# A change to a kernel

A Trainium2 kernel in raw Bass. Each change is traced through the code before it is run; then its result is given, and at the end why.

## The inputs

From the reference program:

~~~python
D_MODEL = 1024
BATCH = 1
SEQ = 512
DEPTH = 2
GRID_W = 64
CTX_LEN = 256
EPS = 1e-6
F32 = jnp.float32
N_EVEN = (DEPTH + 1) // 2
N_ODD = DEPTH // 2
SSD_HEADS = 16
SSD_HEAD_DIM = 64
SSD_INNER = SSD_HEADS * SSD_HEAD_DIM
SSD_GROUPS = 2
SSD_R = SSD_HEADS // SSD_GROUPS
SSD_STATE = 128
SSD_BC = SSD_GROUPS * SSD_STATE
SSD_CHUNK = 128
DT_MIN = 1e-3
DT_MAX = 1e-1
MLSTM_HEADS = 4
MLSTM_QK_DIM = 128
MLSTM_V_DIM = 256
MLSTM_QK = MLSTM_HEADS * MLSTM_QK_DIM
MLSTM_INNER = MLSTM_HEADS * MLSTM_V_DIM
MLSTM_CHUNK = 128
CONV_K = 3
CONV_CH = SSD_INNER + 2 * SSD_BC + 2 * MLSTM_QK
CONV_SPLITS = (SSD_INNER, SSD_BC, SSD_BC, MLSTM_QK, MLSTM_QK)
EVEN_SPLITS = (CONV_CH, SSD_INNER, MLSTM_INNER, MLSTM_INNER, 2 * SSD_HEADS, 2 * MLSTM_HEADS, 2 * MLSTM_HEADS)
EVEN_PROJ = sum(EVEN_SPLITS)
EVEN_MIX = SSD_INNER + MLSTM_INNER
ATT_HEAD_DIM = 64
SWA_HEADS = 8
SWA_KV_HEADS = 2
DENSE_HEADS = 8
DENSE_KV_HEADS = 2
WINDOW = 128
BLOCK = 128
ROPE_THETA = 10000.0
N_GROUPS = 4
~~~

The reference program's inputs, by name, type and shape:

~~~text
x: float32 [1, 512, 1024]
c: float32 [1, 1024]
ctx: float32 [1, 256, 1024]
c_ctx: float32 [1024]
ada_w: float32 [2, 1024, 6144]
ada_b: float32 [2, 6144]
norm1_w: float32 [2, 1024]
norm2_w: float32 [2, 1024]
ev_w_in: float32 [1, 1024, 5680]
ev_conv_w: float32 [1, 3, 2560]
ev_conv_b: float32 [1, 2560]
ev_dt_bias: float32 [1, 2, 16]
ev_a_log: float32 [1, 2, 16]
ev_d_skip: float32 [1, 16]
ev_ssd_norm_w: float32 [1, 1024]
ev_ig_bias: float32 [1, 2, 4]
ev_fg_bias: float32 [1, 2, 4]
ev_mlstm_norm_w: float32 [1, 1024]
ev_w_out: float32 [1, 2048, 1024]
od_w_in: float32 [1, 1024, 1536]
od_sink: float32 [1, 8]
od_q_norm_w: float32 [1, 64]
od_k_norm_w: float32 [1, 64]
od_w_out: float32 [1, 1024, 1024]
moe_w_group: float32 [2, 1024, 4]
moe_w_expert: float32 [2, 1024, 16]
moe_w_gate: float32 [2, 4, 4, 1024, 256]
moe_w_up: float32 [2, 4, 4, 1024, 256]
moe_w_down: float32 [2, 4, 4, 256, 1024]
final_norm_w: float32 [1024]
~~~

## The kernel

This version passes the check below. Parts that the changes do not touch are left out, as marked.

~~~python
from contextlib import ExitStack
import numpy as np
import concourse.bass as bass
from concourse import mybir
from concourse.alu_op_type import AluOpType as ALU
F32 = mybir.dt.float32
BF16 = mybir.dt.bfloat16
I32 = mybir.dt.int32
ACT = mybir.ActivationFunctionType
AX = mybir.AxisListType
P = 128
D = 1024
# ... lines 13 to 16 left out
NT = TOK // P
CT = CTX // P
# ... lines 19 to 34 left out
class Chain:
    def __init__(self, eng, sem):
        self.eng, self.sem, self.base, self.n = eng, sem, 0, 0
# ... lines 38 to 50 left out
class Kit:
    def __init__(self, nc, A, out, stack):
        self.nc, self.A, self.out, self.stack = nc, A, out, stack
        self.nsem, self.sems, self.names = 0, [], []
        self.consts = self.keep("consts", [P, NCONST])
        self.pcol = self.keep("pcol", [P, NCOL])
        self.mcol = self.keep("mcol", [P, 2, DEPTH, 2, KD])
        self.scale1 = self.keep("scale1", [P, 2, DEPTH, KD])
        self.ccol = self.keep("ccol", [P, KD, 32])
# ... lines 60 to 71 left out
    def keep(self, name, shape, dt=F32):
        return self.stack.enter_context(self.nc.sbuf_tensor(name, shape, dt))
# ... lines 74 to 87 left out
        S = lambda n: kit.sem("fr_" + n)
# ... lines 89 to 258 left out
def begin_in_even(kit, scope):
    w_in = kit.A["ev_w_in"][0].rearrange("(k p) n -> p k n", p=P)
    kit.w_tail = scope.enter_context(kit.nc.sbuf_tensor("ie_w_tail", [P, KD, TAILW], F32))
    kit.mixed = scope.enter_context(kit.nc.sbuf_tensor("ie_mixed", [P, 3 * KH * TH], F32))
    high = kit.room[:, GATE_COLS * TOK:]
    kit.w_conv = [high[:, h * KD * 2 * P:(h + 1) * KD * 2 * P].rearrange("p (k n) -> p k n", k=KD) for h in range(2)]
    kit.ada_acc1 = high[:, 2 * KD * 2 * P:2 * KD * 2 * P + ADA_W]
    kit.tail_clear, kit.tail_loaded = kit.sem("ie_tail_clear"), kit.sem("ie_tail_loaded")
    kit.w_loaded = [kit.sem(f"ie_w_loaded{h}") for h in range(2)]
    def clear_first(nc):
        nc.gpsimd.memset(kit.w_tail[:, :, :], 0.0).then_inc(kit.tail_clear, 1)
    def load_first(sp):
        sp.wait_ge(kit.tail_clear, 1)
        for at, src, n in ((0, 0, NDT), (32, NDT, NML), (64, NDT + NML, NML)):
            sp.dma_start(kit.w_tail[:, :, at:at + n], w_in[:, :, TAIL0 + src:TAIL0 + src + n]).then_inc(kit.tail_loaded, 16)
        for h in range(2):
            sp.dma_start(kit.w_conv[h][:, :, :], w_in[:, :, h * 2 * P:(h + 1) * 2 * P]).then_inc(kit.w_loaded[h], 16)
    kit.clear_first, kit.load_first = clear_first, load_first
def phase_in_even(kit):
# ... lines 278 to 283 left out
    CLEARS = PAIRS // 2
# ... lines 285 to 295 left out
    with ExitStack() as st:
# ... lines 297 to 323 left out
        LEAST = PLACES[0].passes
        y_rows = kit.y.rearrange("(c p) (h x) -> p c h x", p=P, h=8)
        SHARE = (kit.y.shape[0] // P - LEAST) // (CLEARS - 1)
        at = [LEAST - 1] + [LEAST + i * SHARE for i in range(1, CLEARS)]
# ... lines 328 to 336 left out
        S = lambda n: kit.sem("ie_" + n)
# ... lines 338 to 343 left out
        kit.mod_stored = mod_stored = kit.sem("mod_stored")
# ... lines 345 to 356 left out
        kit.z_stored = z_stored = [S(f"z_stored{s}") for s in range(4)]
        kit.z_all = 16 * ZBLOCKS
# ... lines 359 to 364 left out
        def times_stored(places, q):
            return 16 * len([i for i in places if i <= q and i % 2 == q % 2])
# ... lines 367 to 404 left out
        def gates(dve, V, ch):
            TT, TS, STT, SCAN = V.tensor_tensor, V.tensor_scalar, V.scalar_tensor_tensor, V.tensor_tensor_scan
# ... lines 407 to 409 left out
            def pick(dst, f, b, mf, mb):
                ch(TS(dst, f, mf, None, ALU.mult))
                ch(STT(dst, b, mb, dst, ALU.mult, ALU.add))
# ... lines 413 to 418 left out
            STT(r["e"][:, :], r["x"][:, :], -1.0, r["x"][:, :], ALU.mult, ALU.min)
            STT(g["e"][:, :], g["x"][:, :], -1.0, g["x"][:, :], ALU.mult, ALU.min).then_inc(act_needs, 1)
# ... lines 421 to 439 left out
            ch(STT(r["dt"][:, :], r["x"][:, :], 0.0, r["ln"][:, :], ALU.max, ALU.add))
            ch(TS(r["da"][:, :], r["dt"][:, :], sc["na"][:, :], -1.0, ALU.mult, ALU.mult))
            ch(STT(g["lf"][:, :], g["x"][:, :], 0.0, g["ln"][:, :], ALU.min, ALU.subtract))
# ... lines 443 to 516 left out
        def _(sp):
# ... lines 518 to 524 left out
            for q in range(2, PAIRS):
# ... lines 526 to 528 left out
                for s in range(4):
                    sp.dma_start(y_rows[:, at[i - 1]:at[i], 4 * h + s, :], zeros.unsqueeze(1).to_broadcast([P, at[i] - at[i - 1], BANK // 4])).then_inc(y_cleared, 16)
# ... lines 531 to 688 left out
        def _(pool):
# ... lines 690 to 710 left out
            def given(q, gated, plain):
                z = q - PAIRS
                return (gated, GATED.index(z) + 1) if z in GATED else (plain, q + 1)
# ... lines 714 to 842 left out
        def _(dve):
            V = nc.vector
            TT, TS = V.tensor_tensor, V.tensor_scalar
# ... lines 846 to 995 left out
def begin_recurrent(kit, scope):
    after = kit.room5[:, 2 * (NT + 1) * D:RING * SLOT]
    kit.room, kit.beside = after[:, 0:20 * TOK], after[:, 20 * TOK:20 * TOK + 2 * BANK]
    at = 0
    def part(*shape):
        nonlocal at
        n = int(np.prod(shape))
        at += n
        flat = kit.room[:, at - n:at]
# ... lines 1005 to 1007 left out
    kit.rc_tiles = {n: [] for n, _shape in shapes}
# ... lines 1009 to 1011 left out
    kit.rc_loaded = {n: [kit.sem(f"rc_{n}_loaded{d}") for d in range(2)] for n in kit.rc_tiles}
# ... lines 1013 to 1022 left out
def phase_recurrent(kit):
    nc, consts = kit.nc, kit.consts
    HD, MV = SSD_HEADS * SSD_P, ML_HEADS * ML_V
# ... lines 1026 to 1034 left out
    with ExitStack() as st:
# ... lines 1036 to 1049 left out
        S = lambda n: kit.sem("rc_" + n)
# ... lines 1051 to 1059 left out
        y_last, kit.wr_loaded = S("y_last"), S("wr_loaded")
        first_skip, first_gated, first_squared, first_mean, first_root = (
            S(n) for n in ("first_skip", "first_gated", "first_squared", "first_mean", "first_root"))
        kit.first_loaded = first_loaded = S("first_loaded")
# ... lines 1064 to 1189 left out
        def _(act):
# ... lines 1191 to 1220 left out
            def square(row, groups, at):
                w = HD // groups
                for g in range(groups):
                    last = ACTV(kit.hacc[:, NT, g * w:(g + 1) * w], row[:, g * w:(g + 1) * w], ACT.Square, accum_out=kit.oss[:, at + g:at + g + 1])
                last.then_inc(first_squared, 1)
                act.wait_ge(first_squared, 1 if at else 2)
# ... lines 1227 to 1313 left out
        def _(dve):
            V = nc.vector
            TT, STT = V.tensor_tensor, V.scalar_tensor_tensor
            heads = lambda x: x.rearrange("p (h x) -> p h x", x=SSD_P)
            def mask_scores(n):
# ... lines 1319 to 1322 left out
                STT(qk, qk, float(ML_QK) ** -0.5, mask.unsqueeze(1).to_broadcast([P, ML_HEADS, P]), ALU.mult, ALU.mult).then_inc(cbm_ready, 1)
# ... lines 1324 to 1342 left out
            def invert(n):
# ... lines 1344 to 1347 left out
                STT(den[d][:, :], ps_n[:, :, ML_V], -1.0, den[d][:, :], ALU.mult, ALU.max).then_inc(den_ready, 1)
# ... lines 1349 to 1365 left out
            def keep_c(n):
# ... lines 1367 to 1373 left out
                else:
                    if n == 2:
                        dve.wait_ge(decays_loaded, 32)
                    for h in range(ML_HEADS):
                        last = STT(cst[d][:, h, :], cst[d][:, h, :], sdb[:, 4 * d + h, T:T + 1], ps_n[:, h, 0:NV1], ALU.mult, ALU.add)
# ... lines 1379 to 1381 left out
            for n in range(NS):
# ... lines 1383 to 1387 left out
                if n == NS - 1:
                    dve.wait_ge(first_root, 1)
                    for row, groups, at in ((FIRST_Y, SSD_GROUPS, 0), (FIRST_H, ML_HEADS, SSD_GROUPS)):
                        w = HD // groups
                        for g in range(groups):
                            V.tensor_scalar(row[:, g * w:(g + 1) * w], row[:, g * w:(g + 1) * w], kit.ors[:, at + g:at + g + 1], None, ALU.mult)
# ... lines 1394 to 1415 left out
def phase_out(kit, layer, sources, w_out, K, h_out):
# ... lines 1417 to 1422 left out
    tiles = [(src, t, s, tile0 + t) for s, (src, tile0, n, cond) in enumerate(sources) for t in range(n)]
    count = len(tiles)
    PIECE = 2
    begin_weights(kit, layer)
    with ExitStack() as st:
# ... lines 1428 to 1449 left out
        strips = kit.tokS[:, 3, :] if even else small[:, 536:536 + P]
# ... lines 1451 to 1457 left out
        S = lambda n: kit.sem(f"po{layer}_" + n)
# ... lines 1459 to 1466 left out
        kit.t_stored = t_stored
# ... lines 1468 to 1478 left out
        yrow = lambda n: kit.yacc[:, tiles[n][3], :]
        hrow = lambda n: kit.hacc[:, tiles[n][3], :]
        @block.sync
        def _(sp):
            if even:
                w_view = w_out.rearrange("(k p) n -> p k n", p=P)
            def load_in(n):
                T = tiles[n][3]
# ... lines 1487 to 1492 left out
            def load_h(n):
                src, t, s, T = tiles[n]
# ... lines 1495 to 1518 left out
        def _(pool):
# ... lines 1520 to 1539 left out
            def store(n):
                rows_T = slice(tiles[n][3] * P, (tiles[n][3] + 1) * P)
# ... lines 1542 to 1561 left out
        def _(act):
# ... lines 1563 to 1589 left out
            def take_strips(n):
# ... lines 1591 to 1593 left out
                nc.scalar.copy(strips, ps_s[:, 0:P]).then_inc(strips_out, 1)
# ... lines 1595 to 1629 left out
        def _(dve):
            V = nc.vector
            TT, TS, STT = V.tensor_tensor, V.tensor_scalar, V.scalar_tensor_tensor
# ... lines 1633 to 1639 left out
            def scale(n, sums):
# ... lines 1641 to 1647 left out
                for g in range(NG_M):
                    cols = slice(g * W_M, (g + 1) * W_M)
                    last = STT(hrow(n)[:, cols], hrow(n)[:, cols], rs[:, 2 + g:3 + g], zo[:, 1, cols], ALU.mult, ALU.mult)
# ... lines 1651 to 1656 left out
            def gates(n, c):
                s = tiles[n][2]
# ... lines 1659 to 1669 left out
            def norm(n):
                s = tiles[n][2]
                if n == 0 or tiles[n - 1][2] != s:
                    dve.wait_ge(mod_loaded[s], 48 if s == 0 else 32)
                    STT(sc2[s][:, :], sc2[s][:, :], 1.0, w2[:, :], ALU.add, ALU.mult).then_inc(s2_ready[s], 1)
# ... lines 1675 to 1679 left out
                STT(n1[:, :], h[n % 2][:, :], r2[:, n:n + 1], sc2[s][:, :], ALU.mult, ALU.mult).then_inc(tm_ready, 1)
# ... lines 1681 to 1683 left out
            def fold_router():
# ... lines 1685 to 1689 left out
                for s in range(len(sources)):
                    scale, add = vcol[:, 1 + 2 * s, :], vcol[:, 2 + 2 * s, :]
                    ch(STT(scale, scale, 1.0, vcol[:, 0, :], ALU.add, ALU.mult))
# ... lines 1693 to 1701 left out
            def take_logits(n):
                s = tiles[n][2]
                dve.wait_ge(logits_done, n + 1)
                dve.wait_ge(r2_ready, n + 1)
                STT(kit.logits[:, n, :], ps_r[:, 0:20], r2[:, n:n + 1], shift[:, s, :], ALU.mult, ALU.add).then_inc(logits_out, 1)
# ... lines 1707 to 1739 left out
        def _(pe):
# ... lines 1741 to 1781 left out
                    last = nc.tensor.transpose(ps_t[:, KD + k, :], h[n % 2][:, k * P:(k + 1) * P], consts[:, 0:P])
                last.then_inc(t_turned, 1)
            def turn_columns():
                pe.wait_ge(cols_loaded, 16 * NV)
                nc.tensor.transpose(ps_r[:, 32:32 + NV * KD], vec[:, :], consts[0:NV * KD, 0:NV * KD]).then_inc(cols_turned, 1)
            def sum_shift():
                pe.wait_ge(part_ready, 1)
                nc.tensor.matmul(ps_r[:, BANK - 20 * len(sources):BANK], consts[:, C_ONE:C_ONE + P], part[:, :, :].rearrange("p s n -> p (s n)"),
                                 start=True, stop=True).then_inc(part_summed, 1)
            def logits(n):
                pe.wait_ge(tT_ready, n + 1)
                s = tiles[n][2]
                pe.wait_ge(wrs_ready, s + 1)
                if n == 0:
                    pe.wait_ge(cols_out, 2)
                else:
                    pe.wait_ge(strips_out, n)
                for k in range(KD):
                    j = k % 4
                    last = nc.tensor.matmul(ps_s[32 * j:32 * j + 32, 0:P], wrs[s][:, k, :], tT[:, k, :], start=(k < 4), stop=(k >= 4))
                last.then_inc(strips_done, 1)
            def fold_logits(n):
                pe.wait_ge(strips_out, n + 1)
                if n:
                    pe.wait_ge(logits_out, n)
                nc.tensor.matmul(ps_r[:, 0:20], strips, fold, start=True, stop=True).then_inc(logits_done, 1)
            if even:
                turn(0)
            for n in range(count):
                if not even:
                    product(n, 0)
                    if n >= 2:
                        fold_logits(n - 2)
                    if n:
                        turn_t(n - 1)
                    if n == 1:
                        sum_shift()
                    product(n, 1)
                    if n == 0:
                        turn_columns()
                    else:
                        logits(n - 1)
                elif n and n + 1 < count:
                    product(n, 0)
                    if n == 2:
                        sum_shift()
                    elif n > 2:
                        logits(n - 2)
                    turn(n + 1)
                    if n > 2:
                        fold_logits(n - 2)
                    product(n, 1)
                    if n == 2:
                        logits(0)
                    turn_t(n - 1)
                    if n == 2:
                        fold_logits(0)
                elif n == 0:
                    first_product()
                    turn_columns()
                    turn(1)
                else:
                    product(n, 0)
                    logits(n - 2)
                    turn_t(n - 1)
                    fold_logits(n - 2)
                    product(n, 1)
                    logits(n - 1)
            fold_logits(count - 2)
            turn_t(count - 1)
            logits(count - 1)
            fold_logits(count - 1)
NGRP, EPG, FF = 4, 4, 256
NEXP = NGRP * EPG
LANE = 32
LANES = P // LANE
# ... lines 1858 to 1865 stand in the diff
        self.first = {q: self.items.index(q) // LANES for q in order}
        self.last = {q: (len(self.items) - 1 - self.items[::-1].index(q)) // LANES for q in order}
        self.base = [LANE * self.items.index(q) if strips[q] else 0 for q in range(NEXP)]
        at = len([q for q in order if self.first[q] < self.passes - 1])
        turns = order[:at] + [NEXP] + order[at:]
        assert RING <= at and len(order) - at < RING and set(order[at:]) <= set(self.items[-LANES:])
        self.slot = {q: ring[i % RING] for i, q in enumerate(turns)}
        self.nth = {q: i // RING + 1 for i, q in enumerate(turns)}
        self.before = {q: turns[i - RING] if i >= RING else None for i, q in enumerate(turns)}
        self.whole = self.slot[NEXP]
        self.times = [len([q for q in order if self.slot[q] == s]) for s in range(RING)]
        self.ends = [max(self.last[q] for q in order if self.slot[q] == s) for s in range(RING)]
        free = [(self.last[turns[i - RING]] + part * 1.5, i, part) for i in range(RING, len(turns)) for part in range(2)]
        self.loads = [(turns[i], part) for _at, i, part in sorted(free) if (turns[i], part) != (NEXP, 0)]
        rows, price, most = tiles * P * 2, sorted(LANE * n + 1 for n in strips), 0
        price = [c for c in price if c < P]
        while price and rows >= price[0]:
            rows, most, price = rows - price[0], most + 1, price[1:]
# ... lines 1884 to 1891 stand in the diff
NCK = MAXCH + 1
NMORE = 2 * NT
R_TIE, R_PART, R_TILE, R_NUM, R_EDGE = 0, 4, 5, 5 + 2 * NT, 5 + 2 * NT + NEXP
R_ROW = R_EDGE + NCK + 1
NROUTE = R_ROW + P
NPLACE = DEPTH * 3 * NEXP
def host_route():
    r = np.zeros((P, NROUTE + NPLACE), np.float32)
    r[:, R_TIE:R_TIE + 4] = [4, 3, 2, 1]
    r[:, R_PART] = np.arange(P)
    r[:, R_TILE:R_TILE + 2 * NT] = np.arange(2 * NT) // 2
    r[:, R_NUM:R_NUM + NEXP] = np.arange(NEXP)
    r[:, R_EDGE:R_EDGE + NCK + 1] = P * np.arange(NCK + 1)
# ... lines 1905 to 1911 stand in the diff
def route_stage(kit, layer, tile0, N, st, ps_one, ps_two):
    nc, consts = kit.nc, kit.consts
    NQ, NE = 2 * N, NCK + 1
    places = PLACES[layer]
    sb = lambda n, s, d=F32: st.enter_context(nc.sbuf_tensor(f"rt{layer}_{n}", s, d))
    tab, strict_b, ones_b = kit.tab, kit.strict_b, kit.ones_b
    top, tot, pg, m1, m2, e2 = (sb(n, [P, N, 1]) for n in ("top", "tot", "pg", "m1", "m2", "e2"))
    tie, ohg, ex, sel, oh1, oh2, rest = (sb(n, [P, N, 4]) for n in ("tie", "ohg", "ex", "sel", "oh1", "oh2", "rest"))
    prod = sb("prod", [P, N, 4, 4])
    full = [sb(f"full{a}", [P, N, NEXP]) for a in range(2)]
    slots = sb("slots", [P, N, NEXP])
    both = sb("both", [P, N, NEXP], BF16)
    cnt, key, place, more, end, shift, ones16, ident = (sb(n, [P, NEXP]) for n in ("cnt", "key", "place", "more", "end", "shift", "ones16", "ident"))
    over = sb("over", [P, NEXP, NMORE])
    above, at_place, by_place = sb("above", [P, NEXP, NEXP]), sb("at_place", [P, NEXP, NEXP]), sb("by_place", [P, NEXP, NEXP])
    looked, limits = sb("looked", [P, 2, NEXP, NEXP]), sb("limits", [P, 2, NEXP])
    beyond = sb("beyond", [P, N, NEXP])
    cmp, cexp = sb("cmp", [P, MAXGEN, NEXP]), sb("cexp", [P, MAXGEN])
    LATE = LATE_TILES[layer]
    keep, above_it, within = sb("keep", [P, LATE, 2]), sb("above_it", [P, LATE, 2]), sb("within", [P, LATE, 2])
    posm, late_hot = sb("posm", [P, LATE, 2]), sb("late_hot", [P, LATE, 2, P])
    kit.late_hot = late_hot
    posf, reach, row = sb("posf", [P, N, 2]), sb("reach", [P, NQ]), sb("row", [P, NQ])
    past = sb("past", [P, NQ, NE])
    row_hot, ids = sb("row_hot", [P, NQ, P], BF16), sb("ids", [P, NQ, 2, NE], BF16)
    sums, split = sb("sums", [P, 2, NE]), sb("split", [P, 2, NCK])
    ps_rank, ps_tot, ps_first = ps_one[:, 0:N * NEXP], ps_one[:, N * NEXP:(N + 1) * NEXP], ps_two[:, BANK - 2:BANK]
    ps_list = ps_two
    first, key0, hot0, ids0 = sb("first", [P, 2]), sb("key0", [P, N]), sb("hot0", [P, N, P], BF16), sb("ids0", [P, N, 2], BF16)
    S = lambda n: kit.sem(f"rt{layer}_" + n)
    exp_asked, exp_given, chosen, counted, spread, placed, given, listed = (
        S(n) for n in ("exp_asked", "exp_given", "chosen", "counted", "spread", "placed", "given", "listed"))
    slots_ready, named, chain_v = S("slots_ready"), S("named"), S("chain_v")
    given_act = S("given_act")
    ids0_ready, hot0_ready, first_listed, first_ready, planned, weighed = (
        S(n) for n in ("ids0_ready", "hot0_ready", "first_listed", "first_ready", "planned", "weighed"))
    kit.planned, kit.weighed = planned, weighed
    def sync(sp):
        for tiles_stored in kit.t_stored:
            sp.wait_ge(tiles_stored, 16 * (N // 2))
        for piece in range(EARLY[layer], 3 * places.fixed):
            load_early(kit, sp, layer, piece)
        sp.wait_ge(named, 1)
        for i, q in enumerate(places.order[:RING]):
            if i == 3:
                for rows_loaded in kit.x_loaded:
                    sp.wait_ge(rows_loaded, 16)
                if layer:
                    kit.load_final_row(sp)
            if q >= places.fixed:
                e = sp.value_load(kit.plan[0:1, q:q + 1], min_val=0, max_val=NEXP - 1)
                kit.load_gu(sp, e, places.slot[q])
                kit.load_d(sp, e, places.slot[q])
    def gpsimd(pool):
        G = nc.gpsimd
        G.tensor_copy(ids0[:, :, 0], tab[:, R_PART:R_PART + 1].to_broadcast([P, N]))
        G.tensor_copy(ids0[:, :, 1], tab[:, R_TILE + 2 * tile0:R_TILE + 2 * tile0 + NQ].rearrange("p (n a) -> p n a", a=2)[:, :, 0]).then_inc(ids0_ready, 1)
        for tiles_stored in kit.t_stored:
            pool.wait_ge(tiles_stored, 16 * (N // 2))
        pool.wait_ge(first_ready, 1)
        kit.gather_pass(pool, 0, 0)
        pool.wait_ge(spread, 1)
        G.tensor_tensor(ids[:, :, 1, :], past[:, :, :], tab[:, R_TILE + 2 * tile0:R_TILE + 2 * tile0 + NQ].unsqueeze(2).to_broadcast([P, NQ, NE]), ALU.mult).then_inc(given, 1)
        pool.wait_ge(slots_ready, 1)
        kit.gather_pass(pool, 1, 1)
    def scalar(act):
        act.wait_ge(exp_asked, 1)
        nc.scalar.activation(ex[:, :, :], ex[:, :, :], ACT.Exp).then_inc(exp_given, 1)
        act.wait_ge(exp_asked, 2)
        nc.scalar.activation(e2[:, :, :], e2[:, :, :], ACT.Exp).then_inc(exp_given, 1)
    def scalar_late(act):
        act.wait_ge(spread, 1)
        nc.scalar.activation(ids[:, :, 0, :], past[:, :, :], ACT.Copy, scale=tab[:, R_PART:R_PART + 1]).then_inc(given_act, 1)
    def tensor(pe):
        pe.wait_ge(chosen, 1)
        for n in range(N):
            last = nc.tensor.matmul(ps_tot, ones_b[:, :], both[:, n, :], start=(n == 0), stop=(n == N - 1))
        last.then_inc(counted, 1)
        for n in range(N):
            for q in range(n):
                nc.tensor.matmul(ps_rank[:, n * NEXP:(n + 1) * NEXP], ones_b[:, :], both[:, q, :], start=(q == 0), stop=False)
            last = nc.tensor.matmul(ps_rank[:, n * NEXP:(n + 1) * NEXP], strict_b[:, :], both[:, n, :], start=(n == 0), stop=True)
        last.then_inc(counted, 1)
        pe.wait_ge(hot0_ready, 1)
        pe.wait_ge(ids0_ready, 1)
        for n in range(N):
            last = nc.tensor.matmul(ps_first, hot0[:, n, :], ids0[:, n, :], start=(n == 0), stop=(n == N - 1))
        last.then_inc(first_listed, 1)
        kit.begin_first()
        pe.wait_ge(placed, 1)
        pe.wait_ge(given, 1)
        pe.wait_ge(given_act, 1)
        for q in range(NQ):
            last = nc.tensor.matmul(ps_list[:, 0:2 * NE], row_hot[:, q, :], ids[:, q, :, :].rearrange("p a c -> p (a c)"),
                                    start=(q == 0), stop=(q == NQ - 1))
        last.then_inc(listed, 1)
    def vector(dve):
        V = nc.vector
        TT, TS, STT, RED = V.tensor_tensor, V.tensor_scalar, V.scalar_tensor_tensor, V.tensor_reduce
        ch = kit.route_chain = Chain(dve, chain_v)
        gl, el = kit.logits[:, 0:N, 0:4], kit.logits[:, 0:N, 4:20]
        ch(V.memset(ones16[:, :], 1.0))
        def first_of(oh, x, m):
            ch(TT(tie[:, :, :], x, m[:, :, :].to_broadcast([P, N, 4]), ALU.is_equal))
            ch(TT(tie[:, :, :], tie[:, :, :], tab[:, R_TIE:R_TIE + 4].unsqueeze(1).to_broadcast([P, N, 4]), ALU.mult))
            ch(RED(tot[:, :, 0], tie[:, :, :], AX.X, ALU.max))
            ch(TT(oh[:, :, :], tie[:, :, :], tot[:, :, :].to_broadcast([P, N, 4]), ALU.is_equal))
        ch(RED(top[:, :, 0], gl, AX.X, ALU.max))
        first_of(ohg, gl, top)
        ch(TT(ex[:, :, :], gl, top[:, :, :].to_broadcast([P, N, 4]), ALU.subtract))
        dve.sem_inc(exp_asked, 1)
        ch(TT(prod[:, :, :, :], el.rearrange("p n (g j) -> p n g j", j=4), ohg[:, :, :].unsqueeze(3).to_broadcast([P, N, 4, 4]), ALU.mult))
        ch(RED(sel[:, :, :], prod[:, :, :, :].rearrange("p n g j -> p n j g"), AX.X, ALU.add))
        ch(RED(m1[:, :, 0], sel[:, :, :], AX.X, ALU.max))
        first_of(oh1, sel[:, :, :], m1)
        ch(STT(rest[:, :, :], oh1[:, :, :], NEG, sel[:, :, :], ALU.mult, ALU.add))
        ch(RED(m2[:, :, 0], rest[:, :, :], AX.X, ALU.max))
        first_of(oh2, rest[:, :, :], m2)
        for a, oh in enumerate((oh1, oh2)):
            ch(TT(full[a][:, :, :].rearrange("p n (g j) -> p n g j", j=4), ohg[:, :, :].unsqueeze(3).to_broadcast([P, N, 4, 4]),
                  oh[:, :, :].unsqueeze(2).to_broadcast([P, N, 4, 4]), ALU.mult))
        TT(both[:, :, :], full[0][:, :, :], full[1][:, :, :], ALU.add).then_inc(chosen, 1)
        ch(TT(e2[:, :, :], m2[:, :, :], m1[:, :, :], ALU.subtract))
        dve.sem_inc(exp_asked, 1)
        across = lambda x: x.unsqueeze(1).to_broadcast([P, NEXP, NEXP])
        down = lambda x: x.unsqueeze(2).to_broadcast([P, NEXP, NEXP])
# ... lines 2038 to 2044 stand in the diff
        ch(TT(above[:, :, :], across(key[:, :]), down(key[:, :]), ALU.is_gt))
        dve.wait_ge(first_listed, 1)
        ch(V.tensor_copy(first[:, :], ps_first))
        STT(kit.slots_in[:, 0:1], first[:, 1:2], float(P), first[:, 0:1], ALU.mult, ALU.add).then_inc(first_ready, 1)
        ch(RED(place[:, :], above[:, :, :], AX.X, ALU.add))
        ch(TT(by_place[:, :, :], across(place[:, :]), down(tab[:, R_NUM:R_NUM + NEXP]), ALU.is_equal))
        ch(TT(by_place[:, :, :], by_place[:, :, :], across(tab[:, R_NUM:R_NUM + NEXP]), ALU.mult))
        ch(RED(ident[:, :], by_place[:, :, :], AX.X, ALU.add))
        ch(V.tensor_copy(kit.plan[:, 0:NEXP], ident[:, :]))
        dve.sem_inc(named, 1)
        ch(TT(at_place[:, :, :], down(place[:, :]), across(tab[:, R_NUM:R_NUM + NEXP]), ALU.is_equal))
        ch(TT(looked[:, :, :, :], at_place[:, :, :].unsqueeze(1).to_broadcast([P, 2, NEXP, NEXP]),
              mine[:, NEXP:3 * NEXP].rearrange("p (a r) -> p a r", a=2).unsqueeze(2).to_broadcast([P, 2, NEXP, NEXP]), ALU.mult))
        ch(RED(limits[:, :, :], looked[:, :, :, :], AX.X, ALU.add))
        base, limit = limits[:, 0, :], limits[:, 1, :]
        ch(TT(cnt[:, :], ps_tot, limit, ALU.subtract))
        ch(TT(over[:, :, :], cnt[:, :].unsqueeze(2).to_broadcast([P, NEXP, NMORE]), tab[:, R_EDGE:R_EDGE + NMORE].unsqueeze(1).to_broadcast([P, NEXP, NMORE]), ALU.is_gt))
        ch(RED(more[:, :], over[:, :, :], AX.X, ALU.add))
        ch(V.tensor_tensor_scan(end[:, :], ones16[:, :], more[:, :], 0.0, ALU.mult, ALU.add))
        ch(TT(shift[:, :], end[:, :], more[:, :], ALU.subtract))
        ch(TS(shift[:, :], shift[:, :], float(P), float(P * places.passes), ALU.mult, ALU.add))
        ch(TT(shift[:, :], shift[:, :], limit, ALU.subtract))
        ch(TT(shift[:, :], shift[:, :], base, ALU.subtract))
        each = lambda x: x.unsqueeze(1).to_broadcast([P, N, NEXP])
        ch(TT(beyond[:, :, :], rank, each(limit), ALU.is_ge))
        ch(TT(beyond[:, :, :], beyond[:, :, :], each(shift[:, :]), ALU.mult))
        ch(TT(slots[:, :, :], rank, each(base), ALU.add))
        ch(TT(slots[:, :, :], slots[:, :, :], beyond[:, :, :], ALU.add))
        for a in range(2):
            ch(TT(full[a][:, :, :], full[a][:, :, :], slots[:, :, :], ALU.mult))
            ch(RED(posf[:, :, a], full[a][:, :, :], AX.X, ALU.add))
        pos = posf[:, :, :].rearrange("p n a -> p (n a)")
        ch(TT(past[:, :, :], pos.unsqueeze(2).to_broadcast([P, NQ, NE]), tab[:, R_EDGE:R_EDGE + NE].unsqueeze(1).to_broadcast([P, NQ, NE]), ALU.is_ge))
        dve.sem_inc(spread, 1)
        ch(RED(reach[:, :], past[:, :, :], AX.X, ALU.add))
        ch(STT(row[:, :], reach[:, :], -float(P), pos, ALU.mult, ALU.add))
        TT(row_hot[:, :, :], tab[:, R_ROW:R_ROW + P].unsqueeze(1).to_broadcast([P, NQ, P]), row[:, :].unsqueeze(2).to_broadcast([P, NQ, P]), ALU.is_equal).then_inc(placed, 1)
        ch(TT(cmp[:, :, :], tab[:, R_NUM:R_NUM + MAXGEN].unsqueeze(2).to_broadcast([P, MAXGEN, NEXP]),
              end[:, :].unsqueeze(1).to_broadcast([P, MAXGEN, NEXP]), ALU.is_ge))
        ch(RED(cexp[:, :], cmp[:, :, :], AX.X, ALU.add))
        ch(TS(cexp[:, :], cexp[:, :], float(NEXP - 1), None, ALU.min))
        ch(V.tensor_copy(kit.plan[:, NEXP:NEXP + MAXGEN], cexp[:, :]))
        dve.wait_ge(listed, 1)
        ch(V.tensor_copy(sums[:, :, :], ps_list[:, 0:2 * NE].rearrange("p (a c) -> p a c", a=2)))
        ch(TT(split[:, :, :], sums[:, :, 0:NCK], sums[:, :, 1:NE], ALU.subtract))
        ch(STT(split[:, 0, :], split[:, 1, :], float(P), split[:, 0, :], ALU.mult, ALU.add))
        V.tensor_copy(kit.slots_in[:, 1:NCK], split[:, 0, 1:NCK]).then_inc(slots_ready, 1)
        ch(V.tensor_copy(kit.plan[:, NEXP + MAXGEN:NEXP + MAXGEN + 1], end[:, NEXP - 1:NEXP]))
        dve.sem_inc(planned, 1)
        last_at = float(P * (places.passes - 1))
        ch(TS(keep[:, :, :], posf[:, 0:LATE, :], last_at, None, ALU.is_lt))
        ch(TS(above_it[:, :, :], posf[:, 0:LATE, :], last_at + P, None, ALU.is_ge))
        ch(TT(keep[:, :, :], keep[:, :, :], above_it[:, :, :], ALU.add))
        ch(TS(within[:, :, :], posf[:, 0:LATE, :], -(last_at + P), None, ALU.add))
        ch(TT(posm[:, :, :], posf[:, 0:LATE, :], keep[:, :, :], ALU.mult))
        ch(V.tensor_copy(kit.pos[:, 0:LATE, :], posm[:, :, :]))
        if LATE < N:
            ch(V.tensor_copy(kit.pos[:, LATE:N, :], posf[:, LATE:N, :]))
        dve.sem_inc(planned, 1)
    def weigh(dve):
        V = nc.vector
        TT, TS, RED = V.tensor_tensor, V.tensor_scalar, V.tensor_reduce
        ch = kit.route_chain
        dve.wait_ge(exp_given, 2)
        ch(RED(pg[:, :, 0], ex[:, :, :], AX.X, ALU.add))
        ch(TS(m1[:, :, :], e2[:, :, :], 1.0, None, ALU.add))
        ch(TT(pg[:, :, :], pg[:, :, :], m1[:, :, :], ALU.mult))
        ch(V.reciprocal(kit.wts[:, 0:N, 0:1], pg[:, :, :]))
        ch(TT(kit.wts[:, 0:N, 1:2], kit.wts[:, 0:N, 0:1], e2[:, :, :], ALU.mult))
        hot = late_hot[:, :, :, :].rearrange("p t a q -> p (t a) q")
        ch(TT(hot, tab[:, R_ROW:R_ROW + P].unsqueeze(1).to_broadcast([P, 2 * LATE, P]),
              within[:, :, :].rearrange("p t a -> p (t a)").unsqueeze(2).to_broadcast([P, 2 * LATE, P]), ALU.is_equal))
        ch(TT(hot, hot, kit.wts[:, 0:LATE, :].rearrange("p t a -> p (t a)").unsqueeze(2).to_broadcast([P, 2 * LATE, P]), ALU.mult))
        ch(TT(late_hot[:, :, 0, :], late_hot[:, :, 0, :], late_hot[:, :, 1, :], ALU.add))
        dve.sem_inc(weighed, 1)
        TT(kit.wts[:, 0:LATE, :], kit.wts[:, 0:LATE, :], keep[:, :, :], ALU.mult).then_inc(weighed, 1)
    return {"sync": sync, "gpsimd": gpsimd, "scalar": scalar, "scalar_late": scalar_late, "tensor": tensor, "vector": vector, "weigh": weigh}
SLOT = 3 * KD * FF
def begin_weights(kit, layer):
    A = kit.A
    GU = 2 * KD * FF
    kit.wgu = [kit.slot[s][:, 0:GU].rearrange("p (c k f) -> p c k f", c=2, k=KD) for s in range(RING)]
    kit.wd = [kit.slot[s][:, GU:GU + FF // P * D].rearrange("p (k d) -> p k d", d=D) for s in range(RING)]
    kit.wgu_loaded, kit.wd_loaded = ([kit.sem(f"ex{layer}_{n}{j}") for j in range(RING)] for n in ("wgu_loaded", "wd_loaded"))
    kit.w_views = [A[n][layer].rearrange("g e (p k) f -> (g e) p k f", p=P) for n in ("moe_w_gate", "moe_w_up", "moe_w_down")]
    def load_c(sp, e, s, c):
        sp.dma_start(kit.wgu[s][:, c, :, :], kit.w_views[c][bass.ds(e, 1)].rearrange("a p k f -> p (a k) f")).then_inc(kit.wgu_loaded[s], 16)
    def load_gu(sp, e, s):
        for c in range(2):
            load_c(sp, e, s, c)
    def load_d(sp, e, s):
        sp.dma_start(kit.wd[s][:, :, :], kit.w_views[2][bass.ds(e, 1)].rearrange("a p k f -> p (a k) f")).then_inc(kit.wd_loaded[s], 16)
    kit.load_c, kit.load_gu, kit.load_d = load_c, load_gu, load_d
# ... lines 2138 to 2146 stand in the diff
    kit.x_loaded = [kit.sem(f"ex{layer}_x_loaded{j}") for j in range(2)]
    def gather_pass(pool, c, s):
        pool.indirect_dma_start(out=kit.xg[s][:, :], out_offset=None, in_=kit.t,
                                in_offset=bass.IndirectOffsetOnAxis(ap=kit.slots_in[:, c:c + 1], axis=0)).then_inc(kit.x_loaded[s], 16)
    kit.gather_pass = gather_pass
def phase_experts(kit, layer, tile0, N):
    nc, A, consts = kit.nc, kit.A, kit.consts
    places = PLACES[layer]
    NP = places.passes
    WHOLE = places.whole
    LB, WB = NP % 2, (NP - 1) % 2
    times, slot, nth = places.times, places.slot, places.nth
    held = [len([c for c in range(NP - 1) if c % 2 == s]) for s in range(2)]
    PASSES = [(c, c % 2) for c in range(NP - 1)]
    with ExitStack() as st:
        sb = lambda n, s, d=F32: st.enter_context(nc.sbuf_tensor(f"ex{layer}_{n}", s, d))
        ps = lambda n, s: st.enter_context(nc.psum_tensor(f"ex{layer}_{n}", s, F32))
        two = lambda n, s, d=F32: [sb(f"{n}{j}", s, d) for j in range(2)]
        wgu, wd, xg = kit.wgu, kit.wd, kit.xg
        xT, hid, hT, y = two("xT", [P, KD, P]), two("hid", [P, FF]), two("hT", [P, FF // P, P]), two("y", [P, D])
        idx, root = sb("idx", [P, 1], I32), sb("root", [P, 1])
        LATE = LATE_TILES[layer]
        late_w = sb("late_w", [P, LATE, P])
        gu = ps("ps_gu", [P, 2, 2, FF])
        ps_gu = [gu[:, j, :, :] for j in range(2)]
        ps_h, ps_x, ps_d = ps("ps_h", [P, 2, FF]), ps("ps_x", [P, KD, P]), ps("ps_d", [P, D])
        S = lambda n: kit.sem(f"ex{layer}_" + n)
        passed, whole_free = S("passed"), S("whole_free")
        late_turned, late_taken = S("late_turned"), S("late_taken")
        kit.late_summed = late_summed = S("late_summed")
        route = route_stage(kit, layer, tile0, N, st, ps_d[:, 0:BANK], ps_d[:, BANK:D])
        wgu_loaded, wd_loaded, x_loaded, y_stored = kit.wgu_loaded, kit.wd_loaded, kit.x_loaded, [S(f"y_stored{j}") for j in range(2)]
        idx_ready, gu_ready, silu_ready, hid_ready, x_turned, xT_act, xT_dve, h_turned, hT_ready, d_ready, y_act, y_dve = (
            S(n) for n in ("idx_ready", "gu_ready", "silu_ready", "hid_ready", "x_turned", "xT_act", "xT_dve", "h_turned", "hT_ready", "d_ready", "y_act", "y_dve"))
        ps_late = ps_gu[WB][:, :, :].rearrange("p a f -> p (a f)")
        block = st.enter_context(nc.Block(no_gpsimd_drain=True))
        def late_sum(t):
            if t == 2:
                return gu[:, :, :, :].rearrange("p j a f -> p (j a f)")
            return ps_d[:, :] if t == 1 else ps_x[:, :, :].rearrange("p k q -> p (k q)")
        kit.late_sum = late_sum
        def chunks(eng):
            eng.wait_ge(kit.planned, 1)
            return eng.value_load(kit.plan[0:1, NEXP + MAXGEN:NEXP + MAXGEN + 1], min_val=1, max_val=MAXGEN)
        @block.sync
        def _(sp):
            route["sync"](sp)
            sp.sem_inc(whole_free, 1)
            for q, part in places.loads:
                old = places.last[places.before[q]]
                if q == NEXP:
                    sp.wait_ge(gu_ready, old + 1)
                    n = chunks(sp)
                    with sp.Fori(0, n) as i:
                        e = sp.value_load(kit.plan[0:1, bass.ds(i + NEXP, 1)], min_val=0, max_val=NEXP - 1)
                        sp.wait_ge(whole_free, i + 1)
                        kit.load_gu(sp, e, WHOLE)
                        sp.wait_ge(d_ready, old + 1)
                        kit.load_d(sp, e, WHOLE)
                    continue
                e = sp.value_load(kit.plan[0:1, q:q + 1], min_val=0, max_val=NEXP - 1)
                if part == 0:
                    sp.wait_ge(gu_ready, old + 1)
                    kit.load_gu(sp, e, slot[q])
                else:
                    sp.wait_ge(d_ready, old + 1)
                    kit.load_d(sp, e, slot[q])
            if layer == 0:
                kit.load_odd_small(sp)
                wait_alone(sp, d_ready, n + NP, passed)
                kit.load_odd(sp)
            else:
                kit.load_final(sp)
                kit.final["sync"](sp)
        @block.gpsimd
        def _(pool):
# ... lines 2223 to 2244 left out
        def _(pe):
# ... lines 2246 to 2257 left out
            def gate_up(c, k0=0, k1=KD):
# ... lines 2259 to 2263 left out
                mine = places.items[c * LANES:(c + 1) * LANES]
                for q in sorted(set(mine)):
                    if places.first[q] == c:
                        pe.wait_ge(wgu_loaded[slot[q]], 32 * nth[q])
                for k in range(k0, k1):
                    for j, q in enumerate(mine):
                        rows = slice(j * LANE, (j + 1) * LANE)
                        last = MM(ps_gu[s][rows, :, :], xT[s][:, k, rows], wgu[slot[q]][:, :, k, :], start=(k == 0), stop=(k == KD - 1))
# ... lines 2272 to 2278 left out
            def down(c, s, nth_of):
                mine = places.items[c * LANES:(c + 1) * LANES]
                for q in sorted(set(mine)):
                    if places.first[q] == c:
                        pe.wait_ge(wd_loaded[slot[q]], 16 * nth[q])
# ... lines 2284 to 2288 left out
                for h in range(2):
                    for k in range(FF // P):
                        for j, q in enumerate(mine):
                            rows = slice(j * LANE, (j + 1) * LANE)
                            last = MM(ps_d[rows, h * BANK:(h + 1) * BANK], hT[s][:, k, rows], wd[slot[q]][:, k, h * BANK:(h + 1) * BANK],
# ... lines 2294 to 2359 left out
        def _(act):
# ... lines 2361 to 2367 left out
            def give(c, s, stored, at=None):
# ... lines 2369 to 2375 left out
                act.dma_start(kit.y[bass.ds((c if at is None else at) * P, P), :], y[s][:, :]).then_inc(y_stored[s], 16)
# ... lines 2377 to 2466 left out
    kit.fx, kit.fgate, kit.fw = sb("x", [P, NT - CT, D]), sb("gate", [P, D]), sb("w", [P, D])
    over = kit.room5[:, 2 * SLOT:4 * SLOT].rearrange("p (a t d) -> p a t d", a=3, d=D)
    kit.fya, kit.fyb, kit.fxn = over[:, 0, :, :], over[:, 1, :, :], over[:, 2, :, :]
    kit.fx_loaded, kit.frow_loaded = kit.sem("fn_x_loaded"), kit.sem("fn_row_loaded")
    kit.fya_loaded, kit.fyb_loaded = ([kit.sem(f"fn_{n}{t}") for t in range(NT - CT)] for n in ("ya_loaded", "yb_loaded"))
# ... lines 2472 to 2480 left out
    kit.load_final_row, kit.load_final, kit.gather_final = load_first, load_rows, gather_rows
def last_stage(kit, st):
    nc = kit.nc
    N = NT - CT
# ... lines 2485 to 2488 left out
    OWN = 2
    diag = sb("diag", [P, (N - OWN) * 2 * P])
    S = lambda n: kit.sem("fn_" + n)
    ya_loaded, yb_loaded = kit.fya_loaded, kit.fyb_loaded
    summed, h_ready, squared, mean_ready, rs_ready, xn_ready, stored, warm = (
        S(n) for n in ("summed", "h_ready", "squared", "mean_ready", "rs_ready", "xn_ready", "stored", "warm"))
    kit.late_added = h_ready
    diag_ready = S("diag_ready")
    def diag_of(t, a):
        at = ((t - OWN) * 2 + a) * P
        return diag[:, at:at + P]
# ... lines 2500 to 2528 left out
    def add(dve, t):
        STT = nc.vector.scalar_tensor_tensor
# ... lines 2531 to 2537 left out
        STT(x[:, t, :], ya[:, t, :], kit.wts[:, t, 0:1], x[:, t, :], ALU.mult, ALU.add).then_inc(summed, 1)
        dve.wait_ge(summed, 2 * t + 1)
        dve.wait_ge(yb_loaded[t], 16)
        STT(x[:, t, :], yb[:, t, :], kit.wts[:, t, 1:2], x[:, t, :], ALU.mult, ALU.add).then_inc(summed, 1)
    def vector(dve):
        V = nc.vector
        TT, TS, STT = V.tensor_tensor, V.tensor_scalar, V.scalar_tensor_tensor
# ... lines 2545 to 2548 left out
        def norm(t):
# ... lines 2550 to 2554 left out
            STT(xn[:, t, :], whole(t), rs[:, t:t + 1], fw[:, :], ALU.mult, ALU.mult).then_inc(xn_ready, 1)
# ... lines 2556 to 2565 left out
    kit.final = {"residual": residual, "experts": experts, "scalar": scalar, "add": add, "vector": vector, "sync": sync}
HD, HEADS, KVH = 64, 8, 2
QKV = 1536
HALF_W = 768
# ... lines 2570 to 2582 left out
    kit.od_w = kit.room5[:, 2 * SLOT:4 * SLOT].rearrange("p (k n) -> p k n", n=QKV)
    kit.odd_slots = (2, 3)
    kit.wn_row, kit.rope = sb("wn_row", [P, 2, HD]), sb("rope", [P, NT - CT, NROPE])
    kit.sink = sb("sink", [P, 8])
    kit.cya, kit.cyb = [sb("ya0", [P, D])], [sb("yb0", [P, D])]
    kit.cx, kit.cgate = [sb(f"x{j}", [P, D]) for j in range(3)], [sb(f"gate{s}", [P, D]) for s in range(2)]
    S = lambda n: kit.sem("io_" + n)
    kit.od_loaded, kit.small_loaded, kit.gate_loaded = [S(f"od_loaded{c}") for c in range(3)], S("small_loaded"), S("gate_loaded")
    kit.cx_loaded, kit.cy_loaded = ([S(f"{n}{j}") for j in range(3)] for n in ("cx_loaded", "cy_loaded"))
# ... lines 2592 to 2613 left out
    kit.load_odd_small, kit.load_odd_later, kit.gather_odd = load_small, load_later, gather_rows
    kit.load_odd = load_first
def phase_in_odd(kit):
# ... lines 2617 to 2619 left out
    with ExitStack() as st:
        sb = lambda n, s, d=F32: st.enter_context(nc.sbuf_tensor(f"io_{n}", s, d))
        ps = lambda n, s: st.enter_context(nc.psum_tensor(f"io_{n}", s, F32))
        for n, tiles in (("ya", kit.cya), ("yb", kit.cyb)):
            tiles.extend(sb(f"{n}{j}", [P, D]) for j in range(1, RING))
# ... lines 2625 to 2638 left out
        S = lambda n: kit.sem("io_" + n)
# ... lines 2640 to 2649 left out
        KV, QS, QD = range(3)
# ... lines 2651 to 2697 left out
        def _(pe):
# ... lines 2699 to 2707 left out
            def product(c, T, n):
# ... lines 2709 to 2719 left out
                for k in range(KD):
# ... lines 2721 to 2726 left out
                    else:
                        at = 0 if c == QS else HALF_W
                        last = MM(ps_w[c][:, :], lhsT, w[:, k, at:at + 512], start=(k == 0), stop=(k == KD - 1))
# ... lines 2730 to 2834 left out
        def _(dve):
            V = nc.vector
            TT, TS, STT = V.tensor_tensor, V.tensor_scalar, V.scalar_tensor_tensor
            ch = Chain(dve, chain_v)
            dve.wait_ge(kit.gate_loaded, 32)
            def norm(n):
# ... lines 2841 to 2844 left out
                else:
                    dve.wait_ge(y_loaded[j], n // RING * 32 + 32)
                    dve.wait_ge(first_scaled, n + 1)
                    STT(ya[j][:, :], yb[j][:, :], kit.wts[:, n, 1:2], ya[j][:, :], ALU.mult, ALU.add).then_inc(summed, 1)
# ... lines 2849 to 2952 left out
def phase_attention(kit):
# ... lines 2954 to 2965 left out
    with ExitStack() as st:
# ... lines 2967 to 2978 left out
        S = lambda n: kit.sem("at_" + n)
# ... lines 2980 to 3013 left out
        def _(pe):
# ... lines 3015 to 3018 left out
            def slot(what):
# ... lines 3020 to 3023 left out
            def scores(g):
# ... lines 3025 to 3029 left out
                else:
                    tiles = key_tiles(i, 0)[CT:]
                    lo, hi = tiles[0] * P, (tiles[-1] + 1) * P
# ... lines 3033 to 3040 left out
            def turn(g):
                i, kind, j = GROUPS[g]
                for u in range(2):
                    pe.wait_ge(p_ready, 2 * g + u + 1)
                    for h, tiles in enumerate(halves(i, kind)):
                        bank = slot(("t", g, u, h))
                        for m, t in enumerate(tiles):
                            last = TR(bank[:, m * P:(m + 1) * P], sc[g % RING][u][:, t * P:(t + 1) * P], consts[:, 0:P])
                        last.then_inc(t_ready, 1)
            def weigh(b, part):
                i, kind = b // 2, b % 2
                tiles = key_tiles(i, kind)
# ... lines 3053 to 3058 left out
                for t in part:
                    for u in range(2):
                        at = kind * HALF_W + 640 + u * HD
                        last = MM(ps_o[u * HD:(u + 1) * HD, :], proj[:, tiles[t], at:at + HD], pT[b % 2][u][:, t, :, :].rearrange("p j q -> p (j q)"),
                                  start=(t == 0), stop=(t == len(tiles) - 1))
                if len(tiles) - 1 in part:
                    last.then_inc(o_ready, 1)
            def turn_rec(b):
                bank = slot(("rec", b))
                pe.wait_ge(rec_ready, b + 1)
                TR(bank[0:8, 0:P], rec[:, b % 2, :], consts[:, 0:P]).then_inc(t_ready, 1)
            def spread_rec(b):
# ... lines 3071 to 3073 left out
                bank = slot(("spread", b))
# ... lines 3075 to 3095 left out
        def _(act):
# ... lines 3097 to 3111 left out
            def copy(g):
                i, kind, j = GROUPS[g]
                tiles = halves(i, kind)[0]
                for u in range(2):
                    what = ("t", g, u, 0)
                    act.wait_ge(t_ready, place[what] + 1)
                    nc.scalar.copy(pT[g // 4 % 2][u][:, 0:len(tiles), j, :], ps_t[place[what] % 3][:, 0:len(tiles) * P].rearrange("p (t q) -> p t q", q=P)).then_inc(t_act, 1)
# ... lines 3119 to 3134 left out
        def _(dve):
            V = nc.vector
            TT, TS = V.tensor_tensor, V.tensor_scalar
# ... lines 3138 to 3158 left out
            def copy(g, u):
                i, kind, j = GROUPS[g]
                tiles = halves(i, kind)[1]
                what = ("t", g, u, 1)
                dve.wait_ge(t_ready, place[what] + 1)
                V.tensor_copy(pT[g // 4 % 2][u][:, tiles[0]:tiles[-1] + 1, j, :], ps_t[place[what] % 3][:, 0:len(tiles) * P].rearrange("p (t q) -> p t q", q=P)).then_inc(t_dve, 1)
# ... lines 3165 to 3199 left out
def program(nc, A, out):
    with ExitStack() as stack:
        kit = Kit(nc, A, out, stack)
        kit.mod = kit.dram("mod", [2, DEPTH * 6 * D])
        kit.feat, kit.tokc, kit.zvo = kit.dram("feat", [NCH, P, TOK]), kit.dram("tokc", [TOK, CONV_CH]), kit.dram("zvo", [TOK, ZVO])
        kit.ac_rows, kit.M_rows, kit.w_rows = kit.dram("ac_rows", [NDT, TOK]), kit.dram("M_rows", [NML, TOK]), kit.dram("w_rows", [NML, TOK])
        kit.cd_rows, kit.sd_rows = kit.dram("cd_rows", [NDT, NT]), kit.dram("sd_rows", [NML, NT])
        kit.h_mid, kit.h_next, kit.t = (kit.dram(n, [TOK, D]) for n in ("h_mid", "h_next", "t"))
        kit.y = kit.dram("y", [MAXCH * P, D])
        kit.logits, kit.wts = kit.keep("logits", [P, NT, 20]), kit.keep("wts", [P, NT, 2])
        kit.pos, kit.plan = kit.keep("pos", [P, NT, 2], I32), kit.keep("plan", [P, NEXP + MAXGEN + 1], I32)
        kit.slots_in = kit.keep("slots_in", [P, NCK], I32)
        kit.tab, kit.strict_b, kit.ones_b = kit.keep("tab", [P, NROUTE]), kit.keep("strict_b", [P, P], BF16), kit.keep("ones_b", [P, P], BF16)
        kit.wr = kit.keep("wr", [P, KD, 20])
        kit.room5 = kit.keep("room5", [P, RING * SLOT])
        kit.slot = [kit.room5[:, s * SLOT:(s + 1) * SLOT] for s in range(RING)]
        def hold(scope, name, shape):
            return scope.enter_context(nc.sbuf_tensor(name, shape, F32))
        with ExitStack() as scope:
# ... lines 3219 to 3224 left out
            with ExitStack() as both:
                begin_recurrent(kit, both)
# ... lines 3227 to 3233 left out
        with ExitStack() as scope:
# ... lines 3235 to 3245 left out
            low, high = kit.room5[:, 0:2 * SLOT], kit.slot[4]
# ... lines 3247 to 3263 left out
def kernel(**inputs):
# ... lines 3265 to 3271 left out
    for name in _INS + list(tables):
        a = tables[name] if name in tables else _np.ascontiguousarray(inputs[name])
        arrays[f"in_{name}_dram"] = a
        A[name] = nc.dram_tensor(f"in_{name}_dram", a.shape, _mybir.dt.from_np(a.dtype), kind="ExternalInput").ap()
# ... lines 3276 to 3279 left out
~~~

## The check

Each version is built for the chip and then run in the instruction-level simulator with its race detector on. The run must end, and the outputs must be finite and agree with the reference within bounds. A version can fail by a data race, a semaphore race, a deadlock, NaN or inf, wrong values, a read of memory that it has not written, or a refusal by the build. The simulator fills memory that was never written with NaN and refuses most reads of bytes that still belong to an earlier tile.

## Change 1, to the kernel above

~~~diff
--- before.py
+++ after.py
@@ -1858,8 +1858,9 @@
 RING = 5
 MAXGEN = 16
 class Places:
-    def __init__(self, tiles, fixed, strips, order, ring):
-        self.fixed, self.strips, self.order = fixed, strips, order
+    def __init__(self, tiles, early, strips, order, ring):
+        self.early, self.strips, self.order = early, strips, order
+        self.fixed = fixed = len(early)
         self.items = [q for q in order for _ in range(strips[q])]
         assert len(strips) == NEXP and len(self.items) % LANES == 0 and sorted(order) == [q for q in range(NEXP) if strips[q]]
         self.passes = len(self.items) // LANES
@@ -1884,8 +1885,8 @@
         assert most + rows // P <= MAXGEN
         rest, others = tiles * P * 2 - LANE * sum(strips[:fixed]), NEXP - fixed
         assert rest > others * LANE * strips[fixed] and set(self.items[0:LANES]) == {0}
-PLACES = [Places(NT, 2, [5, 5, 2, 5, 5, 4, 4, 4, 3, 3, 3, 2, 2, 2, 2, 1], [0, 4, 1, 5, 13, 12, 10, 3, 7, 6, 9, 15, 11, 14, 8, 2], [0, 4, 1, 2, 3]),
-          Places(NT - CT, 3, [4, 4, 4, 0, 4, 4, 3, 3, 3, 2, 2, 2, 2, 1, 1, 1], [0, 11, 1, 9, 2, 10, 12, 7, 15, 6, 5, 8, 4, 13, 14], [0, 2, 1, 3, 4])]
+PLACES = [Places(NT, [0, 1], [5, 5, 2, 5, 5, 4, 4, 4, 3, 3, 3, 2, 2, 2, 2, 1], [0, 4, 1, 5, 13, 12, 10, 3, 7, 6, 9, 15, 11, 14, 8, 2], [0, 4, 1, 2, 3]),
+          Places(NT - CT, [1, 0, 2], [4, 3, 3, 0, 4, 4, 3, 3, 2, 2, 2, 2, 1, 1, 1, 1], [0, 5, 12, 1, 2, 8, 9, 7, 4, 6, 11, 13, 15, 10, 14], [0, 2, 3, 1, 4])]
 EARLY = [2 * 3 - 1, 3 * 3]
 LATE_TILES = [1, NT - CT]
 MAXCH = PLACES[0].passes + MAXGEN
@@ -1905,7 +1906,7 @@
     r[:, R_ROW:R_ROW + P] = np.arange(P) - P
     for layer, places in enumerate(PLACES):
         at = NROUTE + 3 * NEXP * layer
-        r[:, at:at + NEXP] = [(places.fixed - e) * (1 << 18) if e < places.fixed else NEXP - 1 - e for e in range(NEXP)]
+        r[:, at:at + NEXP] = [(places.fixed - places.early.index(e)) * (1 << 18) if e in places.early else NEXP - 1 - e for e in range(NEXP)]
         r[:, at + NEXP:at + 2 * NEXP] = places.base
         r[:, at + 2 * NEXP:at + 3 * NEXP] = [LANE * n for n in places.strips]
     return r
@@ -2038,7 +2039,7 @@
         mine = kit.ccol[:, :, :].rearrange("p k c -> p (k c)")[:, 3 * NEXP * layer:3 * NEXP * (layer + 1)]
         dve.wait_ge(counted, 2)
         rank = ps_rank.rearrange("p (n e) -> p n e", e=NEXP)
-        ch(STT(key0[:, :], rank[:, :, 0], 1.0, both[:, :, 0], ALU.add, ALU.mult))
+        ch(STT(key0[:, :], rank[:, :, places.early[0]], 1.0, both[:, :, places.early[0]], ALU.add, ALU.mult))
         ch(TS(key0[:, :], key0[:, :], -float(P + 1), None, ALU.add))
         TT(hot0[:, :, :], tab[:, R_ROW:R_ROW + P].unsqueeze(1).to_broadcast([P, N, P]), key0[:, :].unsqueeze(2).to_broadcast([P, N, P]), ALU.is_equal).then_inc(hot0_ready, 1)
         ch(STT(key[:, :], ps_tot, float(NEXP), mine[:, 0:NEXP], ALU.mult, ALU.add))
@@ -2138,9 +2139,9 @@
 def load_early(kit, sp, layer, piece):
     q, c = piece // 3, piece % 3
     if c < 2:
-        kit.load_c(sp, q, PLACES[layer].slot[q], c)
+        kit.load_c(sp, PLACES[layer].early[q], PLACES[layer].slot[q], c)
     else:
-        kit.load_d(sp, q, PLACES[layer].slot[q])
+        kit.load_d(sp, PLACES[layer].early[q], PLACES[layer].slot[q])
 def begin_experts(kit, layer, scope):
     nc = kit.nc
     kit.xg = [scope.enter_context(nc.sbuf_tensor(f"ex{layer}_xg{j}", [P, D], F32)) for j in range(2)]
~~~

### Trace

1. The hunks in order.
 - `Places.__init__` takes a list `early` and sets `self.fixed = fixed = len(early)`.
 - `PLACES[0]` gets `[0, 1]` and keeps the rest. `PLACES[1]` gets `[1, 0, 2]`, new strips, order and ring `[0, 2, 3, 1, 4]`. This touches weight slots, load order and pass count.
 - `host_route` ranks the early experts by their index in `early`.
 - `key0` reads column `places.early[0]` of `rank` and `both`.
 - `load_early` uses expert `early[q]` with slot `slot[q]`.

2. Constructor asserts, layer 1. The strips sum to 4+3+3+0+4+4+3+3+2+2+2+2+1+1+1+1 = 36, so 36 % 4 = 0 and `passes` is 9 (before: 40 and 10). The order holds 15 places, all but 3, which has 0 strips. Items: 0 at 0-3, 5 at 4-7, 12 at 8, 1 at 9-11, 2 at 12-14, 8 at 15-16, 9 at 17-18, 7 at 19-21, 4 at 22-25, 6 at 26-28, 11 at 29-30, 13 at 31, 15 at 32, 10 at 33-34, 14 at 35. Twelve places have `first` below 8, so `at` = 12. Then 5 <= 12, 15-12 = 3 < 5, and {15,10,14} lies in the last four items. `set(items[0:4]) == {0}` holds.

3. Is MAXGEN still enough? `rows` is 1024. The prices below 128 are 1, four of 33, four of 65, four of 97. Subtracting gives 1023, 891, 631, 243 with `most` = 13; 243//128 = 1, so 14 <= 16. The other assert: rest = 1024 - 320 = 704 > 13*32*0. That also keeps `min_val=1` of `chunks` true: 704 or more rows reach non-early experts, and the largest sits at place 3 with limit 0.

4. Slots. `turns` = 0,5,12,1,2,8,9,7,4,6,11,13,NEXP,15,10,14 over ring 0,2,3,1,4. Places 0, 1, 2 get slots 0, 1, 4. The old ring gave place 0 slot 0, place 1 (turn 2) slot 1, place 2 slot 4. Early loads for layer 1 therefore write the same three slots, clear of `odd_slots = (2, 3)`. NEXP is turn 12, slot 3; before it was turn 13, also slot 3.

5. Does an early load and a dynamic load hit one slot? In `sync`, `EARLY[1]` = 9 = 3*fixed, so that loop is empty. `order[:RING]` = 0,5,12,1,2; only 5 (slot 2) and 12 (slot 3) satisfy `q >= places.fixed`. The `i == 3` wait on `x_loaded` now comes after both, whereas place 9 in slot 3 used to follow it. That wait covers gathers from `kit.t` into `xg`, which is not part of `room5`, and the `t_stored` waits and `named` stand before the loop. The moved load loses no protection that those semaphores supplied.

6. Can SP deadlock in the new load order? Sorted keys: 8gu 0, 9gu 1, 8d 1.5, 7gu 2, 4gu 2, 9d 2.5, 6gu 3, 7d and 4d 3.5, 11gu and 13gu 4, 6d 4.5, 11d and 13d 5.5, 15gu 6, NEXP 6.5, 10gu and 14gu 7, 15d 7.5, then 10d and 14d. First trip: 8gu waits `gu_ready` 1; pass 0 uses only place 0. Middle: 6gu waits `gu_ready` 4; pass 3 uses 2,2,2,8, all loaded. 11gu waits 5; pass 4 uses 8,9,9,7, loaded. Last before the loop: 15gu waits 7; pass 6 uses 4,4,6,6, loaded. Every weight of pass 7 (6,11,11,13) precedes the NEXP loop, so `whole_free` can advance after the ordinary passes. Places 15, 10, 14 are needed only in pass 8; the old order likewise left 13's down part and all of 14 until after NEXP.

7. Is a slot overwritten early? 15 goes to slot 1 after place 4, whose last pass is 6, waiting `gu_ready` 7 and `d_ready` 7. 10 goes to slot 4 after 6 (last 7), waiting 8. 14 goes to slot 0 after 11 (last 7), waiting 8. NEXP follows 7 (last 5), waiting 6. Each wait is `old + 1`. `nth` of place 1 is 3//5+1 = 1, matching 32 on `wgu_loaded[1]` from two pieces of 16.

8. Which expert stands at place 0? Layer 1 constants are 3<<18 for expert 1, 2<<18 for expert 0, 1<<18 for expert 2. Counts add at most 1024*16 = 16384, so order is fixed and sums stay below 2^24, inside the exact range the Trainium skill's VectorE page gives. `place` counts larger keys: expert 1 gets 0, expert 0 gets 1, expert 2 gets 2. `load_early` loads `early[0]` = 1 into `slot[0]`: it agrees with `plan`. Layer 0 reproduces its old numbers.

9. Does the first gather match? `key0` = rank - 128 for chosen tokens of expert 1, else -129, against `arange(P) - P`. Rank 0 matches row 0, rank 127 row 127; rank 128 gives 0 and matches nothing, consistent with limit 4*32 = 128 and base 0. Both columns are written before: `both` precedes `chosen`, and `rank` is covered by `counted` 2. The PSUM operand is one of two inputs, which is legal. The column offset is 4-byte (or 2-byte in BF16) aligned.

10. Parity. NP 10 to 9 turns `WB` from 1 to 0, `LB` from 0 to 1, `held` from [5,4] to [4,4]. Layer 0 sums to 52 strips, NP = 13, so the shared formulas already run with odd NP and even `held`. Layer 1 alone runs `kit.final` and `late_sum(2)`, which spans both `gu` banks including `ps_late` in bank WB. Those waits are in left-out lines; nothing printed hard-codes 10 or a bank.

11. Do the final rows still fit? They use slots 2 and 3. The last users are 13 (pass 7) in slot 2 and NEXP in slot 3; the places loaded after the whole chunks use 1, 4, 0. `ends` follows the ordinary places by formula, NEXP not among them. `last_at` = 1024 and `float(P * places.passes)` = 1152 move together, and chunks reach at most 9+14 = 23 of MAXCH 29, so `y` stays in bounds.

12. Weighing: expert identity, first gather, slots and load order agree in every printed place. The riskiest new access is the early write of expert 1 into slot 0; the line giving it 3<<18 in `host_route` closes it. The remaining risk is the changed parity in layer 1's unprinted tail. The forecast is a pass.

Verdict before the run: it passes the check (chance of passing: 85 in 100).

### Result

The version passed the check. It also gave the right result on a Trainium2 chip.

## Why change 1 passed

A near version failed with a data race:

~~~text
RaceCondition: Single-core race (core 0)
WRITE(room5) without proper synchronization with prior op READ(room5) which is PE instruction #4170, but this WRITE is only synchronized with PE instructions through #4168. The current op is SDMA packets on SWDGE queue 0 (qPoolDynamic) engines 0,1,2,3,4,5,6,7,8,9,10,11,12,13,14,15 (#119 on engine 0).
Prior Instruction I-12170 :  PE Matmult out=[dt.float32@ex1_ps_gu_set+33280:[[1024, 32], [1, 512]]] in=[dt.float32@room5_set+18432:[[30720, 128], [2048, 2], [1, 256]], dt.float32@ex1_xT1_set+32:[[1024, 128], [1, 32]]] start_tensor_calc=True stop_tensor_calc=False tile_size=(128, 32) tile_position=(0, 32) 
[cut]
~~~

From that version to this one:

~~~diff
--- before.py
+++ after.py
@@ -1887,5 +1887,5 @@
         assert rest > others * LANE * strips[fixed] and set(self.items[0:LANES]) == {0}
 PLACES = [Places(NT, [0, 1], [5, 5, 2, 5, 5, 4, 4, 4, 3, 3, 3, 2, 2, 2, 2, 1], [0, 4, 1, 5, 13, 12, 10, 3, 7, 6, 9, 15, 11, 14, 8, 2], [0, 4, 1, 2, 3]),
-          Places(NT - CT, [1, 0, 2], [4, 3, 3, 0, 4, 4, 3, 3, 2, 2, 2, 2, 1, 1, 1, 1], [0, 12, 2, 1, 7, 15, 8, 6, 11, 5, 10, 4, 14, 13, 9], [0, 2, 4, 1, 3])]
+          Places(NT - CT, [1, 0, 2], [4, 3, 3, 0, 4, 4, 3, 3, 2, 2, 2, 2, 1, 1, 1, 1], [0, 5, 12, 1, 2, 8, 9, 7, 4, 6, 11, 13, 15, 10, 14], [0, 2, 3, 1, 4])]
 EARLY = [2 * 3 - 1, 3 * 3]
 LATE_TILES = [1, NT - CT]
~~~

The ring order was the easiest place to break. The final phase overlays weight slots 2 and 3: `over = kit.room5[:, 2 * SLOT:4 * SLOT]`. The last pass (8) must therefore read neither slot, unless the writes of the final phase wait for it. With the passing `order` and ring `[0, 2, 3, 1, 4]`, items 32 to 35 are places 15, 10, 10, 14, in slots 1, 4, 4, 0. Slot 2 ends with place 13 in pass 7 and slot 3 with NEXP.

The near version's order ends 14, 13, 9 with ring `[0, 2, 4, 1, 3]`. Place 13 is item 33, second lane of pass 8, turn 14, slot 3. The message agrees. Offset 18432 is 3 * 6144, the start of slot 3. Output offset 33280 is row 32 (32 * 1024) plus 512, bank 1. `xT1` is buffer `LB` = 9 % 2 = 1. The writer is a Pool-queue DMA, likely `gather_final` into `fyb`, which spans 16384 to 20479, so tile 2 starts at 18432. It is ordered only through PE #4168, before the reading matmul #4170. The gather's wait is left out; it likely covers earlier PE work. The rule comes from the code and message: the overlaid slots need their last reader before the point the gather waits for.

The trace in hindsight. Step 11 decided it: it gave slot 2 to place 13 in pass 7, slot 3 to NEXP, and slots 1, 4, 0 to the places loaded after the whole chunks. One reason is false: step 3 says that 704 or more rows reach non-early experts, but the early experts may take more than their 320 strip rows. The conclusion `min_val=1` stands, because an early expert above its limit overflows into a whole chunk, and if none does, the 704 rows do reach the others and the largest of them, at place 3, has limit 0. The other counts hold. Recounted: 36 strips, 9 passes, `at` = 12, `most` = 13 plus 1, and `held` [4, 4]. Step 11 leaned on `ends`, which no line reads, and step 12 called the early write into slot 0 the riskiest, while the near version's race lay in the slots of step 11. Step 10 rested on left-out waits; the pass, on simulator and chip, settles the parity doubt for this input.

To carry over. When a change reorders places or a slot ring, map every item of the last pass to its slot and compare those slots with any buffer that a following phase overlays on the same storage.
